# A change to a kernel

A Trainium2 kernel in raw Bass. Each change is traced through the code before it is run; then its result is given, and at the end why.

## The inputs

From the reference program:

~~~python
D_MODEL = 1024
BATCH = 1
SEQ = 256
DEPTH = 2
CHUNK = 128
N_SGU_GROUPS = 8
SGU_WIDTH = D_MODEL
SGU_GROUP = SGU_WIDTH // N_SGU_GROUPS
DIFF_HEAD_DIM = 64
N_DIFF_HEADS = D_MODEL // (2 * DIFF_HEAD_DIM)
DIFF_QK_WIDTH = N_DIFF_HEADS * 2 * DIFF_HEAD_DIM
DIFF_V_WIDTH = N_DIFF_HEADS * 2 * DIFF_HEAD_DIM
Q_BLOCK = 128
ROPE_THETA = 10000.0
N_BRANCH = 2
IN_WIDTH = 2 * SGU_WIDTH + 2 * DIFF_QK_WIDTH + DIFF_V_WIDTH + N_BRANCH * D_MODEL
SPLITS = [SGU_WIDTH, 2 * SGU_WIDTH, 2 * SGU_WIDTH + DIFF_QK_WIDTH,
          2 * SGU_WIDTH + 2 * DIFF_QK_WIDTH,
          2 * SGU_WIDTH + 2 * DIFF_QK_WIDTH + DIFF_V_WIDTH]
D_FF = 2816
ALPHA = (2.0 * DEPTH) ** 0.25
BETA = (8.0 * DEPTH) ** -0.25
LN_EPS = 1e-5
CHUNK_2 = 64
HEAD_DIM = 64
NORM_EPS = 1e-6
D_RWKV = D_MODEL // 2
N_RWKV_HEADS = D_RWKV // HEAD_DIM
D_CONV = D_MODEL // 2
CONV_WIDTH = 31
LORA_DECAY = 64
LORA_ICLR = 64
LORA_GATE = 128
GN_EPS = 1e-5 * HEAD_DIM
CONV_LN_EPS = 1e-5
N_C_LAYERS = DEPTH // 2
def setup_inputs(seed=0):
    out = dict(first_inputs(seed))
    for name, value in second_inputs(seed + 1).items():
        if name != "x":
            out[name + "_2"] = value
    return out
def setup_inputs(seed=0):
    import zlib
    import numpy as np
    out = dict(_drawn_inputs(seed))
    spreads = {}
    factors = {'gate_b': 8.0,
     'sgu_ln_g': 8.0,
     'sgu_ln_b': 8.0,
     'sgu_b': 8.0,
     'diff_ln_g': 8.0,
     'a_lnx_g_2': 4.812,
     'a_lnx_b_2': 3.525,
     'b_ln_g_2': 3.396,
     'b_ln_b_2': 3.613,
     'c_q_norm_g_2': 7.673,
     'c_k_norm_g_2': 8.0}
    for name, (base, spread) in spreads.items():
        noise = np.random.default_rng([zlib.crc32(name.encode()), seed]).standard_normal(out[name].shape)
        drawn = base * np.exp(spread * noise) if base else spread * noise
        out[name] = __import__('jax').numpy.asarray(drawn.astype(out[name].dtype))
    for name, factor in factors.items():
        out[name] = (out[name] * factor).astype(out[name].dtype)
    return out
~~~

## The kernel

This version passes the check below. Parts that the changes do not touch are left out, as marked.

~~~python
import math
from contextlib import ExitStack
import numpy as np
import concourse.bass as bass
import concourse.mybir as mybir
P = 128
T = 256
TB = T // P
D = 1024
KT = D // P
FF = 2816
STEP = 256
STEPS = FF // STEP
BODIES = (STEPS - 3) // 4
DEPTH = 2
HALF = 512
SLOTS = 6
UNIT = 2048
LN_EPS = 1e-5
RMS_EPS = 1e-6
ALPHA = (2.0 * DEPTH) ** 0.25
GROUPS = 8
DHEADS = 8
HD = 64
ROPE_THETA = 10000.0
NEG = -1e30
IN1 = 7168
COL_U, COL_Q, COL_V, COL_G = 0, 2048, 4096, 5120
RH = 8
LORA = 256
RW = 512
# ... lines 32 to 37 stand in the diff
DIFF_GENS = (11, 7)
class Counts:
    def __init__(self, engine, held):
        self.engine, self.held = engine, held
        self.seen = {n: 1 for n in STARTED}
    def so_far(self, name):
        return self.seen.get(name, 0)
    def count(self, name, k=1):
        self.seen[name] = self.seen.get(name, 0) + k
    def next(self, name, k=1):
        self.count(name, k)
        return self.so_far(name)
    def hold(self):
        self.engine.sem_inc(self.held, 1)
USED = ("x", "w_in", "gate_b", "sgu_ln_g", "sgu_ln_b", "sgu_w", "sgu_b", "lam", "diff_ln_g", "w_branch", "w_out",
        "ffn_w1", "ffn_w3", "ffn_w2", "ln_g", "ln_b",
        "norm_gains_2", "ffn_w_gate_2", "ffn_w_up_2", "ffn_w_down_2", "a_w_in_2", "a_shift_mu_2",
        "a_decay_up_2", "a_decay_base_2", "a_iclr_up_2", "a_iclr_base_2", "a_gate_up_2", "a_k_k_2", "a_k_a_2",
        "a_r_k_2", "a_lnx_g_2", "a_lnx_b_2", "b_conv_w_2", "b_conv_b_2", "b_ln_g_2", "b_ln_b_2", "ab_w_out_2",
        "c_w_in_2", "c_forget_bias_2", "c_q_norm_g_2", "c_k_norm_g_2", "c_w_out_2")
def program(nc, a, out):
    f32, f32r, bf16 = mybir.dt.float32, mybir.dt.float32r, mybir.dt.bfloat16
# ... lines 60 to 71 left out
    wh = [sb(f"wh{s}", [P, UNIT], f32r)[:, :] for s in range(4)]
# ... lines 73 to 75 left out
    xTl = sb("xTl", [P, KT, T], f32r)
# ... lines 77 to 80 left out
    hTh = [sb("hTh", [P, 2, T], f32r)]
    hTl = [sb("hTl", [P, 2, T], f32r)]
# ... lines 83 to 95 left out
    def part(at, *shape):
        n = int(np.prod(shape))
# ... lines 98 to 108 left out
    for s, (f_at, h_at, l_at) in enumerate(((4096, 6144, 8192), (0, 10240, 12288)), 4):
        wf.append(part(f_at, UNIT))
        wh.append(over(f"wh{s}", h_at, UNIT)[:, :])
        wl.append(over(f"wl{s}", l_at, UNIT)[:, :])
    hTh.append(over("hTh1", 2048, 2, T))
    hTl.append(over("hTl1", 2560, 2, T))
# ... lines 115 to 149 left out
    sumA_h, sumA_l = (t[5].rearrange("p (j k t) -> p j k t", j=4, k=4) for t in (wh, wl))
# ... lines 151 to 159 left out
    new("tr", "xt_hi", "xt_ready", "x_ready", "gen0", "gen1")
# ... lines 161 to 165 left out
    new("sq", "x_new", "done", "head_var", "head_rstd", "c_ld", "sel_ready", "cumT_ready", "eT1_tr", "eT1_ready")
# ... lines 167 to 173 left out
    SEM = {n: ctx.enter_context(nc.semaphore(n)) for n in names}
# ... lines 175 to 228 left out
    ROW_A, ROW_R, ROW_B, ROW_K = range(4)
    start_bank, first_dt, z_bank, fill_bank = (1, 3, 4, 5), (6, 7, 4, 5), (1, 3), (0, 2)
    FILLS = [(kind, 4 * b + n if kind == "key" else 2 * b + n) for b in range(TB) for kind, count in (("beta", 2), ("key", 4))
             for n in range(count)]
    def merge_group(i):
        return 2 * (i // 12) + i % 2
    def merge_level(i):
        return i % 12 // 2 + 1
    def heads(t):
        return t.rearrange("p (h n) -> p h n", n=HD)
    def per_head(t):
        return t.rearrange("p (h a) -> p h a", a=1).broadcast_to([P, RH, HD])
    def both(t):
        return t.rearrange("p (a n) -> p a n", a=1).broadcast_to([P, TB, t.shape[1]])
    def four(t):
        return t.rearrange("p (a n) -> p a n", a=1).broadcast_to([P, 4, P])
    fqkT = part(0, 2, 8, T)
    fval = part(4096, TB, D)
    fgate = part(6144, TB, D)
    fsq_k = [fgate[:, b, HALF:D] for b in range(TB)]
    sel = part(12288, FOX, P)
# ... lines 250 to 256 stand in the diff
    fabs = hid.rearrange("p b n -> p (b n)")[0:FOX, 0:T]
# ... lines 258 to 264 stand in the diff
        c = Counts(sp, SEM["held"])
        def load(s, *pieces, to=None):
            sp.wait_ge(SEM[f"lo{s}"], c.so_far(f"lo{s}"))
            c.count(f"lo{s}")
            for dst, src in pieces:
                sp.dma_start(dst, src).then_inc(SEM[to or f"ld{s}"], 16)
        def rows(w):
            return w.rearrange("(k p) n -> p k n", p=P)
        def up_unit(w1, w3, j, s, h, to=None):
            dst = wf[s].rearrange("p (k n) -> p k n", k=4)
            load(s, *((dst[:, :, m * STEP:(m + 1) * STEP],
                       rows(w)[:, 4 * h:4 * h + 4, ds(j * STEP, STEP)]) for m, w in enumerate((w1, w3))), to=to)
        def up(w1, w3, j, s):
            for h in range(2):
                up_unit(w1, w3, j, s + h, h)
        def down(w2, j, s=2):
            load(s, (wf[s].rearrange("p (k n) -> p k n", k=2), rows(w2[ds(j * STEP, STEP), :])))
        def half_panel(w, col, s, h):
            load(s, (wf[s].rearrange("p (k n) -> p k n", k=4), rows(w)[:, 4 * h:4 * h + 4, ds(col, HALF)]))
        def panel(w, col, pair):
            for h in range(2):
                half_panel(w, col, 2 * pair + h, h)
        def ffn(w1, w3, w2, led=False, next_led=False, first=False):
# ... lines 288 to 294 left out
            c.count("lo5")
# ... lines 296 to 325 left out
        for l in range(DEPTH):
# ... lines 327 to 329 left out
            for n, pair in enumerate((2, 0, 1, 0, 1, 0, 1, 0, 1, 0, 1, 0, 1)):
                panel(w_in, n * HALF, pair)
# ... lines 332 to 368 left out
        load(4, (wf[4][:, 0:KT * FOX].rearrange("p (k n) -> p k n", k=KT), rows(wc)[:, :, 4 * D:4 * D + FOX]))
        for col, pair in ((HALF, 0), (D + HALF, 1), (2 * D + HALF, 0), (3 * D, 0), (3 * D + HALF, 1)):
            panel(wc, col, pair)
# ... lines 372 to 380 left out
    def _(pool):
# ... lines 382 to 429 left out
        copy = pool.tensor_copy
# ... lines 431 to 483 left out
        pool.tensor_tensor(r_t, r_t, both(r_k), ALU.mult).then_inc(SEM["rk_made"], 1)
        pool.wait_ge(SEM["bonus_done"], c.next("bonus_done"))
        for b in range(TB):
            product(heads(r_t[:, b, :]), heads(rv_t[:, b, :]), per_head(bonus[:, 8 * b:8 * b + 8]))
        product(r_t, r_t, both(lnx_b), ALU.add)
        product(r_t, r_t, g_t)
        pool.tensor_tensor(g_t, g_t, both(lnx_g), ALU.mult).then_inc(SEM["post_made"], 1)
        power(h_rstd[:, 0:8], h_sum[:, 0:8], 8, "head_var", "head_rstd")
        for b in range(TB):
            norm(b)
        power(h_rstd[:, 8:16], h_sum[:, 8:16], 8, "head_var", "head_rstd")
        pool.wait_ge(SEM["ya_ready"], c.next("ya_ready", TB))
        two_norms(0, 3, 0, 4)
        two_norms(0, 5, 1, 0)
        loads = [(fbias, a["c_forget_bias_2"].rearrange("o d -> d o")), (ones_c, a["c_ones"][0:FOX, 0:1])]
        for w, n in enumerate(("c_q_norm_g_2", "c_k_norm_g_2")):
            for m in range(2):
                loads.append((qk_gain[m * HD:(m + 1) * HD, w:w + 1], a[n].rearrange("o d -> d o")))
        for dst, src in loads:
            pool.dma_start(dst, src).then_inc(SEM["c_ld"], 16)
        two_norms(1, 1, 1, 2)
        def head_norms():
# ... lines 506 to 516 stand in the diff
        gains_load(g2[1, 5:6, :], g2[1, 5:6, :])
        for b in range(TB):
            norm(b)
    @block.scalar
    def _(act):
        c = Counts(act, SEM["held"])
        def prep(s, dmas=1):
            act.wait_ge(SEM[f"ld{s}"], c.next(f"ld{s}", 16 * dmas))
            act.wait_ge(SEM[f"used{s}"], c.so_far(f"used{s}"))
            c.count(f"used{s}")
            act.activation(wh[s], wf[s], ACT.Copy).then_inc(SEM[f"hi{s}"], 1)
        def take_x(b, banks=(6, 7)):
            for r in range(2):
                act.wait_ge(SEM["tr"], c.next("tr"))
                act.activation(xTh[:, 4 * r:4 * r + 4, b * P:(b + 1) * P],
                               bank[banks[r]][:, :].rearrange("p (k t) -> p k t", k=4), ACT.Copy).then_inc(SEM["xt_hi"], 1)
        def cast(s, src):
            act.wait_ge(SEM[f"used{s}"], c.so_far(f"used{s}"))
            c.count(f"used{s}")
            act.activation(wh[s], src, ACT.Copy).then_inc(SEM[f"hi{s}"], 1)
        def snapshot(to, s):
            act.wait_ge(SEM[f"used{s}"], c.so_far(f"used{s}"))
# ... lines 539 to 549 left out
        def take_hidden(b, i):
            act.wait_ge(SEM["ht_tr"], c.next("ht_tr"))
            act.activation(hTh[i][:, :, b * P:(b + 1) * P],
# ... lines 553 to 587 left out
        def take_both(i, bk=6):
            act.wait_ge(SEM["ht_tr"], c.next("ht_tr"))
            act.activation(hTh[i][:, :, :], bank[bk][:, :].rearrange("p (k t) -> p k t", k=2), ACT.Copy)\
               .then_inc(SEM["ht_hi"], 1)
        def first_head():
# ... lines 593 to 598 left out
            act.activation(wh[4][:, 0:half], wf[4][:, 0:half], ACT.Copy).then_inc(SEM["first_hi"], 1)
            act.activation(wh[4][:, half:UNIT], wf[4][:, half:UNIT], ACT.Copy).then_inc(SEM["hi4"], 1)
            take_x(1, (2, 3))
            prep(5, 2)
            prep(0, 2)
            first_up(0, 4)
            prep(1, 2)
            act.wait_ge(SEM["used5"], c.so_far("used5"))
            silu(1, 5)
            prep(2)
            take_both(1)
            first_up(0, 4)
            prep(3, 2)
            act.wait_ge(SEM["used1"], c.so_far("used1"))
            silu(1, 5)
            prep(4, 2)
            take_both(0)
            prep(2)
        def ffn(before, after):
            if before:
                skewed_head(before)
            else:
                first_head()
# ... lines 622 to 633 stand in the diff
                    take_both(0, 7)
                    prep(0)
                    act.wait_ge(SEM["used1"], c.so_far("used1"))
                    silus()
                    prep(1, 2)
                prep(4, 2)
                take_both(1)
                prep(2, 2)
                act.wait_ge(SEM["t_made"], c.next("t_made", 3))
                cast(3, wf[4])
                act.wait_ge(SEM["used1"], c.so_far("used1"))
                silus()
                cast(1, wf[1])
                cast(0, wf[0])
                take_both(0)
                snapshot(part_1, 4)
                prep(4)
                act.wait_ge(SEM["c_made"], c.next("c_made"))
                c_silu(C11, C11)
                act.wait_ge(SEM["b22_ld"], c.next("b22_ld", 32))
                cast(2, wf[3])
                snapshot(part_v, 3)
# ... lines 656 to 673 left out
            take_both(1)
            take_both(0, 7)
# ... lines 676 to 720 left out
        def preps(pair):
            prep(2 * pair)
            prep(2 * pair + 1)
# ... lines 724 to 968 left out
        act.activation(wh[4][:, 0:KT * FOX], wf[4][:, 0:KT * FOX], ACT.Copy).then_inc(SEM["hi4"], 1)
# ... lines 970 to 1020 left out
        new_square_sum(0)
        take_x(0)
        prep(0, 2)
        ffn(RMS, None)
        square_sum(1)
    @block.vector
    def _(dve):
        c = Counts(dve, SEM["held"])
        def low(s):
            dve.wait_ge(SEM[f"hi{s}"], c.next(f"hi{s}"))
            c.count(f"used{s}")
            c.count(f"lo{s}")
            dve.tensor_tensor(wl[s], wf[s], wh[s].bitcast(f32), ALU.subtract).then_inc(SEM[f"lo{s}"], 1)
        def low_of(s, src):
            dve.wait_ge(SEM[f"hi{s}"], c.next(f"hi{s}"))
            c.count(f"used{s}")
            c.count(f"lo{s}")
            dve.tensor_tensor(wl[s], src, wh[s].bitcast(f32), ALU.subtract).then_inc(SEM[f"lo{s}"], 1)
        def lows(pair):
            low(2 * pair)
            low(2 * pair + 1)
        def block_sums():
# ... lines 1043 to 1048 stand in the diff
            settle(dve.tensor_tensor(s4, A(0, 0, xTl), A(1, 0, xTl), ALU.subtract))
            dve.tensor_tensor(s1, s1, s2, ALU.add)
            settle(dve.tensor_tensor(s3, s3, s4, ALU.add))
            settle(dve.tensor_tensor(s2, s1, A(0, 0, xTh), ALU.subtract))
            settle(dve.tensor_tensor(s2, s2, A(0, 0, xTl), ALU.subtract))
            settle(dve.tensor_tensor(s4, A(0, 1, xTh), s2, ALU.subtract))
            dve.tensor_tensor(s4, s4, A(0, 1, xTl), ALU.add).then_inc(SEM["t_made"], 1)
            c.count("t_made")
        def block_of(to, part, bk):
            dve.tensor_tensor(to, part, bk, ALU.add).then_inc(SEM["c_made"], 1)
        def c_gated(to, up, half):
            dve.wait_ge(SEM["h_silu"], c.next("h_silu"))
            dve.scalar_tensor_tensor(to[:, 0:STEP], to[:, 0:STEP], half, up[:, STEP:2 * STEP], ALU.mult, ALU.mult)\
               .then_inc(SEM["h_ready"], 1)
        def both_gated(half):
            for b in range(TB):
                ins = gated(b, 4 + b, half)
            ins.then_inc(SEM["h_ready"], 1)
        def settle(ins):
            ins.then_inc(SEM["dve"], 1)
            dve.wait_ge(SEM["dve"], c.next("dve"))
        def take_x(b, banks=(6, 7)):
            for r in range(2):
                dve.wait_ge(SEM["xt_hi"], c.next("xt_hi"))
                at = slice(4 * r, 4 * r + 4), slice(b * P, (b + 1) * P)
                dve.tensor_tensor(xTl[:, at[0], at[1]], bank[banks[r]][:, :].rearrange("p (k t) -> p k t", k=4),
                                  xTh[:, at[0], at[1]].bitcast(f32), ALU.subtract).then_inc(SEM["xt_ready"], 1)
        def gated(b, bk, half):
            dve.wait_ge(SEM["h_silu"], c.next("h_silu"))
            return dve.scalar_tensor_tensor(hid[:, b, :], sil[:, b, :], half, bank[bk][:, STEP:2 * STEP], ALU.mult, ALU.mult)
        def take_hidden(b, i):
            dve.wait_ge(SEM["ht_hi"], c.next("ht_hi"))
            at = slice(b * P, (b + 1) * P)
            dve.tensor_tensor(hTl[i][:, :, at], bank[6][:, :].rearrange("p (k t) -> p k t", k=2)[:, :, at],
                              hTh[i][:, :, at].bitcast(f32), ALU.subtract).then_inc(SEM["ht_ready"], 1)
        def summed(b):
            if b == 0:
                dve.wait_ge(SEM["half"], c.next("half"))
            else:
                dve.wait_ge(SEM["used3"], c.so_far("used3"))
        def moments(src, b):
            for h in range(2):
                ins = dve.bn_stats(stats[:, h, :], src[:, b, h * HALF:(h + 1) * HALF])
            settle(ins)
            c.hold()
            settle(dve.bn_aggr(mv[:, b, :], stats[:, :, :].rearrange("p a b -> p (a b)")))
            dve.tensor_scalar(ve[:, b:b + 1], mv[:, b, 1:2], LN_EPS, None, ALU.add).then_inc(SEM["var"], 1)
        def normalise(dst, src, gb, b, to):
            settle(dve.scalar_tensor_tensor(src[:, b, :], src[:, b, :], mv[:, b, 0:1], gb[:, 0, :], ALU.subtract, ALU.mult))
            dve.wait_ge(SEM["rstd"], c.next("rstd"))
            dve.scalar_tensor_tensor(dst[:, b, :], src[:, b, :], rstd[:, b:b + 1], gb[:, 1, :], ALU.mult, ALU.add)\
               .then_inc(SEM[to], 1)
# ... lines 1101 to 1155 left out
        def take_both(i, bk=6):
            dve.wait_ge(SEM["ht_hi"], c.next("ht_hi"))
            dve.tensor_tensor(hTl[i][:, :, :], bank[bk][:, :].rearrange("p (k t) -> p k t", k=2),
                              hTh[i][:, :, :].bitcast(f32), ALU.subtract).then_inc(SEM["ht_ready"], 1)
        def first_head(half):
            cols = UNIT // 2
            take_x(0)
            dve.wait_ge(SEM["first_hi"], c.next("first_hi"))
            dve.tensor_tensor(wl[4][:, 0:cols], wf[4][:, 0:cols], wh[4][:, 0:cols].bitcast(f32), ALU.subtract)\
               .then_inc(SEM["first_lo"], 1)
            dve.wait_ge(SEM["hi4"], c.next("hi4"))
            c.count("used4")
            c.count("lo4")
            dve.tensor_tensor(wl[4][:, cols:UNIT], wf[4][:, cols:UNIT], wh[4][:, cols:UNIT].bitcast(f32), ALU.subtract)\
               .then_inc(SEM["lo4"], 1)
            take_x(1, (2, 3))
            low(5)
            low(0)
            gated(0, 4, half).then_inc(SEM["h_ready"], 1)
            low(1)
            gated(1, 5, half).then_inc(SEM["h_ready"], 1)
            take_both(1)
            low(2)
# ... lines 1179 to 1184 stand in the diff
        def skewed_head(before, half):
            if before:
                before.variance(1)
                before.scaled(1)
            if before and before.to_rms:
                low(1)
                before.pre_variance(1)
                gated(0, 4, half).then_inc(SEM["h_ready"], 1)
                before.pre_scaled(1)
            else:
                gated(0, 4, half).then_inc(SEM["h_ready"], 1)
                low(1)
            take_hidden(0, 1)
# ... lines 1198 to 1203 stand in the diff
            low(3)
            gated(1, 5, half).then_inc(SEM["h_ready"], 1)
            take_hidden(1, 0)
            low(4)
            low(2)
        def ffn(before, after, half, first=False):
            if first:
                first_head(half)
            else:
# ... lines 1213 to 1222 stand in the diff
                    take_both(1)
                    take_both(0, 7)
                    low(0)
# ... lines 1226 to 1239 stand in the diff
                both_gated(half)
                dve.wait_ge(SEM["t_made"], c.next("t_made"))
                dve.tensor_tensor(wf[2], wf[2], wf[4], ALU.subtract).then_inc(SEM["t_made"], 1)
                low_of(3, wf[4])
                low_of(1, wf[1])
                low_of(0, wf[0])
                take_both(0)
                dve.wait_ge(SEM["t_made"], c.next("t_made"))
                dve.wait_ge(SEM["snap"], c.next("snap"))
                dve.wait_ge(SEM["used2"], c.so_far("used2"))
                block_of(C11, part_1, bankY)
                low(4)
                c_gated(C11, C11, half)
                low_of(2, wf[3])
                low_of(3, wf[2])
                dve.wait_ge(SEM["snap"], c.next("snap", 2))
                block_of(C22, part_5, bankZ)
                low(0)
                c_gated(C22, C22, half)
                low(1)
                if i < BODIES - 1:
                    low(4)
# ... lines 1262 to 1268 left out
            take_both(1)
            take_both(0, 7)
# ... lines 1271 to 1304 left out
        for l in range(DEPTH):
# ... lines 1306 to 1327 left out
            for n in range(4):
                p, at = n % 2, 1 - n % 2
                dve.wait_ge(SEM[f"used{2 * at + 1}"], c.so_far(f"used{2 * at + 1}"))
                for b in range(TB):
                    src = bank[2 * b + at][:, :].rearrange("p (h m d) -> p h m d", m=2, d=HD // 2)
                    r2 = rope2.rearrange("p (h m d) -> p h m d", m=2, d=HD // 2)
                    cos = cs[:, 0:1, b, :].broadcast_to([P, 8, HD])
# ... lines 1335 to 1337 left out
                    for m in range(2):
                        ins = dve.tensor_tensor(r2[:, :, m, :], src[:, :, 1 - m, :],
                                                sin[:, :, m, :].broadcast_to([P, 8, HD // 2]), ALU.mult)
# ... lines 1341 to 1351 left out
            for r in range(2):
                dve.wait_ge(SEM["sgw_tr"], c.next("sgw_tr"))
                dve.tensor_tensor(sgu_wT[:, 4 * r:4 * r + 4, :], bank[4 + r][:, :].rearrange("p (g t) -> p g t", g=4),
                                  tri[:, :].rearrange("p (a t) -> p a t", a=1).broadcast_to([P, 4, P]), ALU.mult)\
# ... lines 1356 to 1414 left out
            def heads_out(b):
                hs = slice(8 * b, 8 * b + 8)
                settle(dve.tensor_tensor(yh[:, hs, :], yh[:, hs, :],
                                         orstd[:, hs].rearrange("p (h a) -> p h a", a=1).broadcast_to([P, 8, P]), ALU.mult))
                dve.tensor_tensor(yh[:, hs, :], yh[:, hs, :], dgain.rearrange("p (a e) -> p a e", a=1).broadcast_to([P, 8, P]),
# ... lines 1420 to 1511 left out
        settle(dve.tensor_tensor(kk_h, kk_h, h_rstd.rearrange("p (h a) -> p h a", a=1).broadcast_to([P, 16, HD]), ALU.mult))
# ... lines 1513 to 1570 left out
        def take_gram(f):
# ... lines 1572 to 1574 left out
            if kind == "key":
                dve.tensor_tensor(k_grams[n // 2][:, 2 * (n % 2):2 * (n % 2) + 2, :, :],
                                  o.rearrange("p (a w t) -> p a w t", a=2, w=2),
                                  gram_m.rearrange("p (a w) t -> p a w t", a=1).broadcast_to([P, 2, 2, P]), ALU.mult)\
# ... lines 1579 to 1588 left out
        def first_state():
# ... lines 1590 to 1593 left out
            for o in range(2):
                f = slice(o * HD, (o + 1) * HD)
                ins = dve.scalar_tensor_tensor(state[f, :, f], bank[0][f, 0:256].rearrange("p (q n) -> p q n", q=4),
                                               1.0 / small_scale, tot_s[f, :].rearrange("p (q a) -> p q a", a=1).broadcast_to([HD, 4, HD]),
# ... lines 1598 to 1625 left out
            if i % 2 and 0 <= i - 3 < len(FILLS):
                take_gram(i - 3)
                take_gram(i - 2)
        def spread(b):
            dve.wait_ge(SEM["yc_sq"], c.next("yc_sq"))
            s = h_sum[:, 8 * b:8 * b + 8]
            settle(dve.tensor_reduce(s, heads(y_sq[:, b, :]), X, ALU.add))
            dve.tensor_scalar(s, s, 1.0 / HD, GN_EPS, ALU.mult, ALU.add).then_inc(SEM["head_var"], 1)
        def gated_y(b):
            t = y_rwkv[:, b, :]
            dve.wait_ge(SEM["head_rstd"], c.next("head_rstd"))
            settle(dve.tensor_tensor(heads(t), heads(t), per_head(h_rstd[:, 8 * b:8 * b + 8]), ALU.mult))
            settle(dve.tensor_tensor(t, t, g_t[:, b, :], ALU.mult))
            dve.tensor_tensor(t, t, r_t[:, b, :], ALU.add).then_inc(SEM["ya_ready"], 1)
        def conv_stats(b):
            settle(dve.bn_stats(stats[:, 0, :], bank[6 + b][:, :]))
            c.hold()
            settle(dve.bn_aggr(mv[:, b, :], stats[:, 0, :]))
            dve.tensor_scalar(ve[:, b:b + 1], mv[:, b, 1:2], LN_EPS, None, ALU.add).then_inc(SEM["var"], 1)
            settle(dve.scalar_tensor_tensor(y_conv[:, b, :], bank[6 + b][:, :], mv[:, b, 0:1], conv_g, ALU.subtract, ALU.mult))
        def out_x(b, r, bk):
            dve.wait_ge(SEM["xt_hi"], c.next("xt_hi"))
            at = slice(4 * r, 4 * r + 4), slice(b * P, (b + 1) * P)
            dve.tensor_tensor(xTl[:, at[0], at[1]], bank[bk][:, :].rearrange("p (k t) -> p k t", k=4),
                              xTh[:, at[0], at[1]].bitcast(f32), ALU.subtract).then_inc(SEM["xt_ready"], 1)
        spread(0)
        dve.wait_ge(SEM["convT"], c.next("convT", TB))
        for b in range(TB):
            conv_stats(b)
        for b in range(TB):
            dve.wait_ge(SEM["rstd"], c.next("rstd"))
            dve.scalar_tensor_tensor(y_conv[:, b, :], y_conv[:, b, :], rstd[:, b:b + 1], conv_b, ALU.mult, ALU.add)\
               .then_inc(SEM["conv_n"], 1)
        dve.wait_ge(SEM["post_made"], c.next("post_made"))
        gated_y(0)
        out_x(0, 1, 6)
        centred(1)
        spread(1)
        out_x(0, 0, 4)
        out_x(1, 1, 7)
        gated_y(1)
        out_x(1, 0, 5)
        low(4)
        low(5)
        full = RmsNorm(1.0)
        full.variance(0)
        full.scaled(0)
        full.pre_variance(0)
        full.pre_scaled(0)
        take_x(0)
        low(0)
        ffn(full, rms, 1.0)
        ffn(rms, rms, 1.0)
        into_mixer(rms)
        def head_squares(squares=fsq):
            for b in range(TB):
                dve.wait_ge(SEM["squared"], c.next("squared"))
                settle(dve.tensor_reduce(fss[:, b, :], squares[b].rearrange("p (h d) -> p h d", d=HD), X, ALU.add))
                dve.tensor_scalar(fss[:, b, :], fss[:, b, :], 1.0 / HD, RMS_EPS, ALU.mult, ALU.add).then_inc(SEM["head_var"], 1)
        def scale_heads(half):
            for b in range(TB):
                dve.wait_ge(SEM["head_rstd"], c.next("head_rstd"))
                t = y[:, b, half * HALF:(half + 1) * HALF].rearrange("p (h d) -> p h d", d=HD)
                dve.tensor_tensor(t, t, frs[:, b, :].rearrange("p (h a) -> p h a", a=1).broadcast_to([P, 8, HD]), ALU.mult)\
                   .then_inc(SEM["rope"], 1)
        def norm_heads(half):
            head_squares()
            scale_heads(half)
        def half_x(b, r, bk):
            dve.wait_ge(SEM["xt_hi"], c.next("xt_hi"))
            at = slice(4 * r, 4 * r + 4), slice(b * P, (b + 1) * P)
            dve.tensor_tensor(xTl[:, at[0], at[1]], bank[bk][:, :].rearrange("p (k t) -> p k t", k=4),
                              xTh[:, at[0], at[1]].bitcast(f32), ALU.subtract).then_inc(SEM["xt_ready"], 1)
        def maxima(h):
            q = h % 2
            dve.wait_ge(SEM[f"s_ready{q}"], c.next(f"s_ready{q}"))
            for j in range(4):
                at = slice(0, P) if j < 2 else slice(P, P + T)
                ins = dve.tensor_reduce(fatt[q][:, j:j + 1], bank[score_banks[q][j % 2]][:, at], X, ALU.max, negate=True)
            ins.then_inc(SEM["smax"], 1)
        def inverses(h):
            dve.wait_ge(SEM["e_ready"], c.next("e_ready", 4))
            settle(dve.reciprocal(fatt[h % 2][:, 8:12], fatt[h % 2][:, 4:8]))
        def take_turned():
            dve.wait_ge(SEM["eT1_tr"], c.next("eT1_tr"))
            dve.tensor_copy(feT[:, 1, :, :], bank[7][:, 0:384].rearrange("p (k t) -> p k t", k=3)).then_inc(SEM["eT1_ready"], 1)
        def take_output(h):
            dve.wait_ge(SEM["o_ready"], c.next("o_ready"))
            dve.tensor_tensor(y[:, :, h * P:(h + 1) * P].rearrange("p b (m e) -> p b m e", m=2),
                              bank[6][:, 0:T].rearrange("p (b m e) -> p b m e", b=TB, m=2),
                              fatt[h % 2][:, 8:12].rearrange("p (b m a) -> p b m a", b=TB, a=1).broadcast_to([P, TB, 2, HD]),
                              ALU.mult).then_inc(SEM["o_out"], 1)
            c.count("o_out")
        def gate_outputs(half):
            dve.wait_ge(SEM["gen0"], c.next("gen0"))
            dve.wait_ge(SEM["o_out"], c.so_far("o_out"))
            at = slice(half * HALF, (half + 1) * HALF)
            for b in range(TB):
                dve.tensor_tensor(y[:, b, at], y[:, b, at], fgate[:, b, at], ALU.mult).then_inc(SEM["hb_ready"], 1)
        head_squares()
        c.count("gen1")
        dve.wait_ge(SEM["hi4"], c.next("hi4"))
        c.count("used4")
        at = slice(0, KT * FOX)
        dve.tensor_tensor(wl[4][:, at], wf[4][:, at], wh[4][:, at].bitcast(f32), ALU.subtract).then_inc(SEM["lo4"], 1)
        scale_heads(0)
        head_squares(fsq_k)
        scale_heads(1)
        c.count("gen0")
        dve.wait_ge(SEM["c_ld"], c.next("c_ld", 16 * 7))
        settle(dve.tensor_scalar(qk_gain[:, 0:1], qk_gain[:, 0:1], HD ** -0.5, None, ALU.mult))
        dve.wait_ge(SEM["used4"], c.so_far("used4"))
        dve.tensor_scalar(flog, bank[1][0:FOX, 0:T], fbias, None, ALU.add).then_inc(SEM["gen1"], 1)
        dve.wait_ge(SEM["gen1"], c.next("gen1"))
        dve.scalar_tensor_tensor(fabs, flog, -1.0, flog, ALU.mult, ALU.max).then_inc(SEM["small_in"], 1)
        lows(0)
# ... lines 1742 to 1747 stand in the diff
        c.count("gen0")
        lows(1)
        maxima(0)
        low(0)
        inverses(0)
        c.count("gen0")
        norm_heads(1)
        maxima(1)
        take_turned()
        low(1)
        inverses(1)
        take_output(0)
        maxima(2)
        take_turned()
        low(2)
        inverses(2)
        take_output(1)
        c.count("gen0")
        norm_heads(1)
        maxima(3)
        take_turned()
        low(3)
# ... lines 1770 to 1815 left out
    def _(pe):
# ... lines 1817 to 1821 left out
        def tile(s, k, q, b, o):
            r = slice(q * HALF, (q + 1) * HALF)
            t = slice(b * P, (b + 1) * P)
            return three(o, xTh[:, k, t], xTl[:, k, t], wh[s][:, r], wl[s][:, r], k == 0, k == KT - 1)
# ... lines 1826 to 1845 left out
        def panel(pair, at):
            free(at)
            for h in range(2):
                whole_unit(2 * pair + h, h, outs(at))
        def x_in():
            pe.wait_ge(SEM["xt_ready"], c.next("xt_ready"))
# ... lines 1852 to 1865 left out
        def down(s, i, b, ks, first=False, last=False):
            t = slice(b * P, (b + 1) * P)
            for k in ks:
                for n in range(2):
                    r = slice(k * D + n * HALF, k * D + (n + 1) * HALF)
                    ins = three(bank[2 * b + n][:, :], hTh[i][:, k, t], hTl[i][:, k, t], wh[s][:, r], wl[s][:, r],
# ... lines 1872 to 1890 left out
        def product(s, lhs, o, start, freed=None):
            pe.wait_ge(SEM[f"lo{s}"], c.next(f"lo{s}"))
            for q, (lh, ll) in enumerate(lhs):
                r = slice(q * HALF, (q + 1) * HALF)
                ins = pe.matmul(o, lh, wh[s][:, r], start=start and q == 0, stop=False, skip_group_check=not start)
# ... lines 1896 to 1898 left out
                ins = pe.matmul(o, ll, wh[s][:, r], start=False, stop=q == 3, skip_group_check=not start)
# ... lines 1900 to 1966 left out
        def ffn(src, ready, nxt):
# ... lines 1968 to 1971 left out
            for i in range(BODIES):
# ... lines 1973 to 1993 left out
                if i == 0:
                    pe.wait_ge(SEM["lo5"], c.next("lo5"))
# ... lines 1996 to 2207 left out
        for k in range(KT):
            for b in range(TB):
                t = slice(b * P, (b + 1) * P)
                r = slice(k * 256, (k + 1) * 256)
                ins = three(bank[2 * b][:, 0:256], xTh[:, k, t], xTl[:, k, t], wh[0][:, r], wl[0][:, r], k == 0, k == KT - 1)
# ... lines 2213 to 2239 left out
        def turn_rows(g, pair, bk):
            for i in range(2):
                q = 2 * (g % 2) + i
                for w, t in enumerate(pair):
# ... lines 2244 to 2392 left out
        def part_unit(s, h, b, bk, start, stop):
# ... lines 2394 to 2396 left out
            for q in range(4):
                k = 4 * h + q
                r = slice(q * HALF, (q + 1) * HALF)
                ins = three(bank[bk][:, :], xTh[:, k, t], xTl[:, k, t], wh[s][:, r], wl[s][:, r], start and q == 0, stop and q == 3)
# ... lines 2401 to 2420 left out
        part_unit(1, 1, 1, 2, True, False)
        pe.wait_ge(SEM["yc_ready"], c.next("yc_ready", TB))
        part_unit(2, 1, 1, 3, True, False)
        x_in()
        part_unit(0, 0, 1, 2, False, True)
        turn(0, y, "x_ready")
        part_unit(3, 0, 1, 3, False, True)
        ffn(y, "x_ready", y)
        ffn(y, "x_ready", y)
        into_mixer(y)
        def turn_heads(half, banks=(6, 7)):
            for b in range(TB):
                pe.wait_ge(SEM["rope"], c.next("rope"))
                for q in range(4):
                    ins = pe.transpose(bank[banks[b]][:, q * P:(q + 1) * P],
                                       y[:, b, half * HALF + q * P:half * HALF + (q + 1) * P], ident[:, :])
                ins.then_inc(SEM["rope_tr"], 1)
        def heads_in():
            pe.wait_ge(SEM["qk_ready"], c.next("qk_ready", 2))
        def scores(h):
            q = h % 2
            for at, t, n in ((0, slice(0, P), P), (P, slice(P, T), T)):
# ... lines 2443 to 2450 stand in the diff
                for m in range(2):
                    ins = pe.matmul(o[m][:, n - P:n], identb, negm, start=False, stop=True)
            ins.then_inc(SEM[f"s_ready{q}"], 1)
        def turn_pairs():
            pe.wait_ge(SEM["e_ready"], c.next("e_ready", 4))
            pe.wait_ge(SEM["o_out"], c.so_far("o_out"))
            c.count("o_out")
            for m, bk, to in ((1, 7, "eT1_tr"), (0, 6, "a_tr")):
                for j in range(3):
                    ins = pe.transpose(bank[bk][:, j * P:(j + 1) * P], fe_t[:, m, j * P:(j + 1) * P], ident[:, :])
                ins.then_inc(SEM[to], 1)
        def outputs(h):
            pe.wait_ge(SEM["aT_ready"], c.next("aT_ready"))
            pe.wait_ge(SEM["eT1_ready"], c.next("eT1_ready"))
            for b in range(TB):
                for m in range(2):
                    o = bank[6][:, (2 * b + m) * HD:(2 * b + m + 1) * HD]
                    for j in range(b + 1):
                        ins = pe.matmul(o, feT[:, m, b + j, :], fval[:, j, h * P + m * HD:h * P + (m + 1) * HD],
                                        start=(j == 0), stop=(j == b))
            ins.then_inc(SEM["o_ready"], 1)
        def half_turn(b, r, bk):
# ... lines 2473 to 2479 left out
        for k in range(KT):
            r = slice(k * FOX, (k + 1) * FOX)
            ins = three(bank[1][0:FOX, 0:T], wh[4][:, r], wl[4][:, r], xTh[:, k, :], xTl[:, k, :], k == 0, k == KT - 1)
# ... lines 2483 to 2494 left out
        pe.wait_ge(SEM["sel_ready"], c.next("sel_ready"))
# ... lines 2496 to 2553 left out
        unit(3, 1, 1, bank[2][:, :])
        ffn(y, "x_ready", None)
    ctx.close()
def constants():
    f = np.float32
    def bf16(t):
        return (t.astype(f).view(np.uint32) >> 16).astype(np.uint16).view(f)
    pos = np.arange(T, dtype=f)
    inv = (f(ROPE_THETA) ** (-np.arange(0, HD, 2, dtype=f) / f(HD))).astype(f)
    ang = pos[:, None] * inv[None, :]
    cos, sin = np.cos(ang).astype(f), np.sin(ang).astype(f)
    rope = np.stack([np.concatenate([cos, cos], 1), np.concatenate([-sin, sin], 1)])
    r = np.arange(P)
    lam = np.array([0.8 - 0.6 * math.exp(-0.3 * l) for l in range(DEPTH)])
    before, up_to = r[:, None] < r[None, :], r[:, None] <= r[None, :]
    first = r[:, None] < HD
    masks = []
    for m in range(7):
        n = 1 << m
        merged = (r[:, None] // (2 * n) == r[None, :] // (2 * n)) & (r[:, None] // n % 2 == 1) & (r[None, :] // n % 2 == 0)
        masks.append((merged | (r[:, None] == r[None, :])).astype(f))
    masks = [masks[0].T] + masks + [2.0 ** 40 * before, 2.0 ** 40 * up_to, up_to.astype(f) - first, before.astype(f) - first,
# ... lines 2576 to 2582 stand in the diff
        "c_rope": np.ascontiguousarray(rope.reshape(2, TB, P, HD).transpose(2, 0, 1, 3)),
        "c_tri": (r[:, None] <= r[None, :]).astype(f),
        "c_laminit": np.ascontiguousarray(np.broadcast_to(np.stack([lam, 1 - lam], 1).astype(f), (P, DEPTH, 2))),
        "c_negm": bf16(np.concatenate([np.zeros((P, P)), np.where(r[None, :] <= r[:, None], 0, NEG)], 1)),
        "c_identb": bf16(np.eye(P)),
    }
def kernel(**inputs):
    import concourse.bacc as bacc
    from concourse.bass_utils import run_bass_kernel_spmd
    nc = bacc.Bacc("TRN2", target_bir_lowering=False, num_devices=1)
    arrays = {n: np.ascontiguousarray(v) for n, v in inputs.items() if n in USED}
    arrays.update(constants())
    f32 = mybir.dt.float32
    a = {n: nc.dram_tensor(f"in_{n}", v.shape, f32, kind="ExternalInput").ap() for n, v in arrays.items()}
    out = nc.dram_tensor("out", (1, T, D), f32, kind="ExternalOutput").ap()
    program(nc, a, out)
    got = run_bass_kernel_spmd(nc, [{f"in_{n}": v for n, v in arrays.items()}], core_ids=[0])
    return got.results[0]["out"]
~~~

## The check

Each version is built for the chip and then run in the instruction-level simulator with its race detector on. The run must end, and the outputs must be finite and agree with the reference within bounds. A version can fail by a data race, a semaphore race, a deadlock, NaN or inf, wrong values, a read of memory that it has not written, or a refusal by the build. The simulator fills memory that was never written with NaN and refuses most reads of bytes that still belong to an earlier tile.

## Change 1, to the kernel above

~~~diff
--- before.py
+++ after.py
@@ -32,6 +32,7 @@
 CONV = 31
 GN_EPS = 1e-5 * HD
 FOX = 16
+SEL = P
 DECAY = -math.exp(-0.5)
 STARTED = [f"{n}{s}" for n in ("lo", "used") for s in range(SLOTS)] + [
     "gen0", "gen1", "s_ready0", "s_ready1", "a_ready", "a_tr", "o_out"]
@@ -250,7 +251,8 @@
     fe_t = part(12288, 2, 384)
     feT = part(13056, 2, 3, P)
     fatt = [part(13824 + 16 * q, 16) for q in range(2)]
-    cumh, cuml = hTh[0][0:FOX, 0, :], hTl[0][0:FOX, 0, :]
+    cum = hTh[0][0:SEL, 0, :]
+    cumh, cuml = hTh[0][0:FOX, 0, :], hTh[0][32:32 + FOX, 0, :]
     fbias = part(14368, 1)[0:FOX, :]
     ones_c = part(14400, 1)[0:FOX, :]
     flog = part(14576, T)[0:FOX, :]
@@ -258,7 +260,7 @@
     qk_gain = part(14448, 2)
     fss = part(14832, TB, 8)
     frs = part(14848, TB, 8)
-    selr = wh[5][0:FOX, :].rearrange("p (a t) -> p a t", a=FOX)
+    selr = wh[5][0:SEL, :].rearrange("p (a t) -> p a t", a=FOX)
     fsq = (rope1, rope2)
     @block.sync
     def _(sp):
@@ -506,11 +508,11 @@
             for b in range(TB):
                 power(frs[:, b, :], fss[:, b, :], 8, "head_var", "head_rstd")
         pool.wait_ge(SEM["used5"], c.next("used5", 7))
-        pool.dma_start(sel[0:FOX, :, :], a["c_sel"]).then_inc(SEM["c_ld"], 16)
+        pool.dma_start(sel[0:SEL, :, :], a["c_sel"]).then_inc(SEM["c_ld"], 16)
         head_norms()
         head_norms()
         pool.wait_ge(SEM["c_ld"], c.next("c_ld", 16 * 7))
-        copy(selr, sel[0:FOX, :, :]).then_inc(SEM["sel_ready"], 1)
+        copy(selr, sel[0:SEL, :, :]).then_inc(SEM["sel_ready"], 1)
         head_norms()
         head_norms()
         two_norms(1, 3, 1, 4)
@@ -622,12 +624,12 @@
             for i in range(BODIES):
                 if i == 0:
                     prep(1, 2)
-                    prep(0)
                     prep(3, 2)
                     act.wait_ge(SEM["t_made"], c.next("t_made"))
                     cast(5, wf[5])
                     act.wait_ge(SEM["used4"], c.so_far("used4"))
                     silus()
+                    prep(0)
                 else:
                     prep(3, 2)
                     take_both(1)
@@ -1043,6 +1045,7 @@
             def A(b, r, t):
                 return t[:, 4 * r:4 * r + 4, b * P:(b + 1) * P].bitcast(f32)
             s1, s2, s3, s4 = (sumA[:, j, :, :] for j in range(4))
+            dve.wait_ge(SEM["lo5"], c.so_far("lo5"))
             dve.tensor_tensor(s1, A(1, 0, xTh), A(1, 1, xTh), ALU.add)
             dve.tensor_tensor(s2, A(1, 0, xTl), A(1, 1, xTl), ALU.add)
             dve.tensor_tensor(s3, A(0, 0, xTh), A(1, 0, xTh), ALU.subtract)
@@ -1179,6 +1182,7 @@
             gated(0, 4, half).then_inc(SEM["h_ready"], 1)
             low(3)
             gated(1, 5, half).then_inc(SEM["h_ready"], 1)
+            block_sums()
             low(4)
             take_both(0)
             low(2)
@@ -1198,6 +1202,7 @@
             low(2)
             gated(0, 5, half).then_inc(SEM["h_ready"], 1)
             take_x(1)
+            block_sums()
             take_hidden(0, 0)
             gated(1, 4, half).then_inc(SEM["h_ready"], 1)
             take_hidden(1, 1)
@@ -1213,10 +1218,10 @@
                 skewed_head(before, half)
             for i in range(BODIES):
                 if i == 0:
-                    block_sums()
+                    low(1)
                     low(3)
+                    low(5)
                     both_gated(half)
-                    low(1)
                     low(0)
                 else:
                     low(3)
@@ -1226,14 +1231,12 @@
                     both_gated(half)
                     low(1)
                 low(4)
+                take_both(1)
                 dve.wait_ge(SEM["b12_ld"], c.next("b12_ld", 32))
                 dve.wait_ge(SEM["lo0"], c.so_far("lo0"))
                 dve.tensor_tensor(wf[0], wf[1], wf[4], ALU.subtract).then_inc(SEM["t_made"], 1)
                 dve.wait_ge(SEM["b22_ld"], c.next("b22_ld", 32))
                 dve.tensor_tensor(wf[1], wf[3], wf[1], ALU.subtract).then_inc(SEM["t_made"], 1)
-                take_both(1)
-                if i == 0:
-                    low(5)
                 dve.wait_ge(SEM["t_made"], c.next("t_made", 2))
                 dve.tensor_tensor(wf[4], wf[1], wf[4], ALU.add).then_inc(SEM["t_made"], 1)
                 low(2)
@@ -1742,6 +1745,7 @@
         dve.wait_ge(SEM["small_out"], c.next("small_out"))
         settle(dve.scalar_tensor_tensor(flog, flog, 0.0, fabs, ALU.min, ALU.subtract))
         settle(dve.tensor_tensor_scan(fabs, ones_c.broadcast_to([FOX, T]), flog, 0.0, ALU.mult, ALU.add))
+        settle(dve.memset(cum.bitcast(f32), 0.0))
         settle(dve.tensor_scalar(cumh, fabs, -1.0, None, ALU.mult))
         dve.scalar_tensor_tensor(cuml, fabs, -1.0, cumh.bitcast(f32), ALU.mult, ALU.subtract)\
            .then_inc(SEM["cumT_ready"], 1)
@@ -2443,8 +2447,7 @@
                 o = [bank[score_banks[q][m]][:, at:at + n] for m in range(2)]
                 for m in range(2):
                     pair = selr[:, 2 * h + m, :]
-                    pe.matmul(o[m], pair, cumh[:, 0:n], start=True, stop=False)
-                    pe.matmul(o[m], pair, cuml[:, 0:n], start=False, stop=False)
+                    pe.matmul(o[m], pair, cum[:, 0:n], start=True, stop=False)
                 for m in range(2):
                     f = slice(m * HD, (m + 1) * HD)
                     pe.matmul(o[m], fqkT[f, 0, h, t], fqkT[f, 1, h, 0:n], start=False, stop=False)
@@ -2576,7 +2579,8 @@
                                     ~first, first]
     return {
         "c_masks": np.concatenate([np.asarray(m, f) for m in masks], 1),
-        "c_sel": np.broadcast_to(np.eye(FOX, dtype=f)[:, :, None], (FOX, FOX, P)).copy(),
+        "c_sel": np.broadcast_to(((r[:, None] < 48) & (r[:, None] // 16 != 1) & (r[:, None] % 16 == r[None, 0:FOX])).astype(f)
+                                 [:, :, None], (SEL, FOX, P)).copy(),
         "c_ones": np.ones((P, P), f),
         "c_ident": np.eye(P, dtype=f),
         "c_mhalf": np.concatenate([np.full((P, P), -0.5, f), np.full((P, 1), HD ** -0.5, f)], 1),
~~~

### Trace

1. The hunks, in order.
- `SEL = P` is added.
- `cum` becomes all 128 partitions of `hTh[0][:,0,:]`. `cumh` is rows 0-15 and `cuml` rows 32-47 of the same tile; `cuml` leaves `hTl[0]`.
- `selr` becomes 128 partitions of `wh[5]`. The `c_sel` DMA and the Pool copy widen with it.
- Scalar body 0: `prep(0)` moves behind `silus()`.
- `block_sums` gains a wait on `lo5`.
- `block_sums()` moves into `first_head` (after `gated(1, 5, half)`) and into `skewed_head` (directly after `take_x(1)`).
- Vector body 0: the order becomes `low(1)`, `low(3)`, `low(5)`, `both_gated`, `low(0)`.
- Vector, every body: `take_both(1)` moves ahead of the `wf[0]`/`wf[1]` differences; in body 0 the late `low(5)` goes.
- A memset of `cum` is added, two score matmuls become one, and the `c_sel` constant changes.

2. Selector constant. `(r<48) & (r//16 != 1) & (r%16 == col)` is true for rows 0-15 and 32-47. The shape (128,16) broadcasts to (128,16,128), matching `sel[0:SEL]`. Contracting with `cum` gives `cumh` row a plus `cuml` row a. All other rows of `cum` must be finite, and the memset writes all 128 partitions over T=256 columns. The value is that of the two old matmuls.

3. Is `cum` ordered? `settle(dve.memset(...))` precedes the settled `cumh` write. `cuml` then reads `fabs` and `cumh`, both starting at partition 0, so the two inputs share a quadrant; only the output starts at 32. The final increment is `cumT_ready`, as before. The memset goes through a float32 view; the printed lines show no builder rule against that, and zero is exact in either dtype.

4. Is `sel` free on the extra partitions? Columns 12288-14335 hold `wl[5]`. The DMA follows `pool.wait_ge(SEM["used5"], ...)`, which is the consumer's release of slot 5 and is not per partition. `selr` in `wh[5]` is released the same way. `fbias` at 14368 and the other small operands lie beyond 14336. `fe_t` overlays `sel`, but its first write follows scores that need `sel_ready`. Closed.

5. Body 0, deadlock question. Scalar: `prep(1,2)`, `prep(3,2)`, wait `t_made`, `cast(5)`, wait `used4`, `silus()`, `prep(0)`. Vector: `block_sums` in the head gives `t_made`, then `low(1)` (hi1), `low(3)` (hi3), `low(5)` (hi5 from `cast(5)`), `both_gated` (silus), `low(0)` (hi0). Each Vector wait is met by a Scalar instruction placed no later than needed. The old Vector code put `low(0)` behind `both_gated`, so TensorE needed no lo0 before the silus. `low(1)` and `low(5)` now come earlier: that advances `lo1` and `lo5`, and puts `low(1)` in front of `low(3)` and both in front of `both_gated`. No cycle is visible; most of TensorE's body is left out.

6. `take_both(1)` ahead of the differences. Scalar runs `prep(4,2)`, `take_both(1)`, `prep(2,2)`, then waits for three more `t_made`. Vector runs `low(4)`, `take_both(1)`, the differences. Scalar's `take_both(1)` needs no `t_made`, so no cycle arises. The removed final `low(5)` is replaced by the one before `both_gated`; the count per ffn is the same.

7. `block_sums` in `first_head`. Does the wait `lo5 >= so_far` pass? `low(5)` stands earlier in the head and has counted, so yes. Scalar's read of `wf[5]` ended before hi5. Its xTl inputs come from `take_x(0)` and `take_x(1, (2, 3))`. Between the latter and `block_sums` stand two `gated` calls waiting `h_silu`; Scalar's silu of block 1 follows TensorE's use of block 1, which waited `xt_ready`. That chain returns to Vector, so the xTl writes are complete before they are read.

8. `block_sums` in `skewed_head`. The order is now `low(2)`, `gated(0, 5, half)`, `take_x(1)`, `block_sums()`, `take_hidden(0, 0)`. `take_x(1)` issues two writes: r=0 to `xTl[:,0:4,128:256]` and r=1 to `xTl[:,4:8,128:256]`, each incrementing `xt_ready`. Vector never waits on `xt_ready`. Next: `dve.wait_ge(SEM["lo5"], ...)`, then `s1` (xTh only), then `s2 = A(1,0,xTl) + A(1,1,xTl)`, which reads exactly those 2 x 4 x 128 columns.

9. Does any wait between write and read cover the xTl writes? The r=1 `xt_hi` wait comes from Scalar, whose second copy depends on `tr` and not on Vector's r=0 result. `lo5` is incremented by `low(5)`, and no `low(5)` lies after `take_x(1)`. `settle` first appears after `s4`, later than `s2`. So neither half is covered by a completed semaphore.

10. Is same-engine program order enough? The Trainium skill's VectorE page states that the drain between instructions does not make a same-engine read-after-write safe, and lists a semaphore or one intervening op as what removed the staleness. `s1` is an intervening op for the r=1 write, so silicon might read correct bytes. The check is a race detector, though, and an intervening op is not a synchronisation. The kernel settles dependent pairs on this engine in several visible places: `s1 + s2` only after a settle, `wf[4]` only after waiting its own `t_made`, `bn_aggr` after `settle(ins)`. That convention indicates the detector asks for a semaphore.

11. Was it closed before? Formerly `block_sums` ran after the whole head, behind `gated(1, 4)` and `gated(1, 5)`, whose `h_silu` waits depend on TensorE having consumed block 1 after `xt_ready`. The move removes those waits from in front of the read. The other reads check out: xTh of block 1 is covered by both `xt_hi` waits, and block 0 of xTl by `gated(0, ...)`.

12. Weighing. Selector packing, body-0 ordering and the `take_both` move all close on the printed lines. The remaining fault is the unordered read of `xTl` block 1 in `skewed_head`, on every ffn that does not use `first_head`, independent of data. It depends on the detector treating same-engine pipelined accesses as unordered, which the `settle` idiom supports. A smaller doubt is the float32-view memset feeding a float32r matmul. The forecast is a reported data race between `take_x(1)` and the second instruction of `block_sums`.

Verdict before the run: it fails with a data race (chance of passing: 29 in 100).

### Result

The version failed with a data race.

~~~text
RaceCondition: Single-core race (core 0)
READ(xTl) without proper synchronization with prior op WRITE(xTl) which is DVE instruction #373, but this READ is only synchronized with DVE instructions through #370.
Prior Instruction I-4713 : DVE TensorTensor wait:S[xt_hi]>=23 out=[dt.float32r@xTl_set+128:[[2048, 128], [256, 4], [1, 128]]] in=[dt.float32@bank6_set:[[512, 128], [1, 512]], dt.float32@xTh_set+128:[[2048, 128], [256, 4], [1, 128]]] op=AluOpType.subtract  update:S[xt_ready]++1
Current Instruction I-4718 : DVE TensorTensor out=[dt.float32@arena_set+512:[[15360, 128], [1, 512]]] in=[dt.float32@xTl_set+128:[[2048, 128], [256, 4], [1, 128]], dt.float32@xTl_set+1152:[[2048, 128], [256, 4], [1, 128]]] op=AluOpType.add 
~~~

## Trying a fix

Step 9 found this fault: prior op #373 is the r=0 subtraction of `take_x(1)`, writing at `xTl_set+128`, and I-4718 is `s2`; synchronization reaches only #370. Settling `s1`, issued after both halves, covers them for either head without needing an absolute `xt_ready` count.

~~~diff
--- before.py
+++ after.py
@@ -1047,5 +1047,5 @@
             s1, s2, s3, s4 = (sumA[:, j, :, :] for j in range(4))
             dve.wait_ge(SEM["lo5"], c.so_far("lo5"))
-            dve.tensor_tensor(s1, A(1, 0, xTh), A(1, 1, xTh), ALU.add)
+            settle(dve.tensor_tensor(s1, A(1, 0, xTh), A(1, 1, xTh), ALU.add))
             dve.tensor_tensor(s2, A(1, 0, xTl), A(1, 1, xTl), ALU.add)
             dve.tensor_tensor(s3, A(0, 0, xTh), A(1, 0, xTh), ALU.subtract)
~~~

The message credits synchronization through an instruction number, and `moments` settles only its last `bn_stats`, so waiting for `s1` should cover both preceding `xTl` writes. `s1` itself reads only `xTh`. The private `dve` count rises and is awaited in the same helper, bringing no visible deadlock. Later score packing or an arena overlap in left-out lines may still hide a second fault; the printed ordering makes a pass more likely than not. Chance of passing: 80 in 100.

The patched version passed the check.

The pass confirms the forecast: awaiting `s1` also orders both halves of `take_x(1)` before `s2`, and nothing hidden appeared in the check; the patched version was not run on a chip. The patch cures the fault. It adds the same wait in `first_head` too, where the trace found existing waits to suffice.

## Why change 1 failed

The rule that decides the case is the detector's: Vector program order does not count as synchronisation, so a read needs an awaited completion of its writer or of a later Vector compute instruction, or an explicit drain. The pass bears out the second form.

Before the change, the `h_silu` waits in `gated(1, 4, half)` and `gated(1, 5, half)` stood in front of the reads; they likely return through TensorE's `xt_ready` wait, in a body partly left out.

Chip harm is unclear. The Trainium skill's VectorE page reports that one intervening op removed the staleness in its measurements. Here `s1` stands between the second write of `take_x(1)` and the read, and nothing in the check shows whether that is enough on silicon.

The trace in hindsight. The forecast before the first run was right. Steps 8 and 9 decided it.

Step 7 is false where it says "Between the latter and `block_sums` stand two `gated` calls". `first_head` has four there: `gated(0, 4, half)` and `gated(1, 5, half)`, twice each. Its conclusion is unaffected.

Step 4 is false where it says that "the other small operands lie beyond 14336". `fatt`, at 13824 and 13840, lies inside the columns of `sel`. Its first printed write, in `maxima`, waits for the `s_ready` that the scores raise, so step 4's conclusion stands.

Steps 7 and 11 rest partly on left-out TensorE lines, and step 4 on the left-out first write of `fe_t`.

The message settles step 10's doubt: an intervening op alone does not satisfy the detector. The patched version shows that the same op does once its completion is awaited. Step 12's smaller doubt, the float32-view memset, remains in the patched version and is accepted by the check. Whether the other `skewed_head` calls race without the patch was not run; the message names one pair.

To carry over. When a block of Vector reads is moved up next to Vector writes of the same tile, list the waits it moved past and check that before the first read a semaphore raised by those writes, or by a later Vector compute instruction, is still awaited, or that an explicit drain stands there.
